# A change to a kernel

A Trainium2 kernel in raw Bass. Each change is traced through the code before it is run; then its result is given, and at the end why.

## The inputs

From the reference program:

~~~python
D_MODEL = 1024
BATCH = 1
SEQ = 256
DEPTH = 1
CHUNK = 64
EPS = 1e-6
GLA_HEADS = 4
GLA_DK = 128
GLA_DV = 128
GLA_LOWRANK = 16
GLA_TAU = 16.0
GLA_QK = GLA_HEADS * GLA_DK
GLA_V = GLA_HEADS * GLA_DV
SGU_GROUPS = 4
SGU_GROUP_DIM = 128
SGU_BLOCK = 128
SGU_W = SGU_GROUPS * SGU_GROUP_DIM
PEER_HEADS = 8
PEER_DKEY = 256
PEER_NKEYS = 128
PEER_TOPK = 16
PEER_EXPERTS = PEER_NKEYS * PEER_NKEYS
PEER_TOKEN_BLOCK = 128
IN_COLS = (GLA_QK, GLA_QK, GLA_V, GLA_V, GLA_LOWRANK, SGU_W, SGU_W, D_MODEL, D_MODEL)
IN_WIDTH = sum(IN_COLS)
GRID_W = 64
CTX_LEN = 256
RET_HEADS = 4
RET_DK = 256
RET_DV = 512
RET_CHUNK = 128
FOURIER_GROUPS = 4
FOURIER_DG = 256
D_FF = 2816
ROPE_BASE = 10000.0
N_MOD = 9
RET_QK = RET_HEADS * RET_DK
RET_V = RET_HEADS * RET_DV
FOURIER_W = FOURIER_GROUPS * FOURIER_DG
IN_COLS_2 = 2 * RET_QK + 2 * RET_V + FOURIER_W + 2 * D_MODEL
_drawn_inputs = setup_inputs
def setup_inputs(seed=0):
    out = dict(first_inputs(seed))
    for name, value in second_inputs(seed + 1).items():
        if name != "x":
            out[name + "_2"] = value
    return out
def setup_inputs(seed=0):
    import zlib
    import numpy as np
    out = dict(_drawn_inputs(seed))
    spreads = {}
    factors = {'gla_norm_g': 3.865,
     'sgu_ln_g': 6.014,
     'sgu_ln_b': 6.093,
     'sgu_b': 3.85,
     'final_g': 2.771,
     'c_ctx_2': 3.789,
     'b_ada_2': 3.154,
     'norm_ffn1_2': 8.0,
     'norm_mix_2': 8.0,
     'ret_gn_w_2': 25.823,
     'norm_ffn2_2': 31.095,
     'norm_final_2': 8.103}
    for name, (base, spread) in spreads.items():
        noise = np.random.default_rng([zlib.crc32(name.encode()), seed]).standard_normal(out[name].shape)
        drawn = base * np.exp(spread * noise) if base else spread * noise
        out[name] = __import__('jax').numpy.asarray(drawn.astype(out[name].dtype))
    for name, factor in factors.items():
        out[name] = (out[name] * factor).astype(out[name].dtype)
    return out
~~~

## The kernel

This version passes the check below. Parts that the changes do not touch are left out, as marked.

~~~python
import concourse.bass as bass
from concourse import mybir
from contextlib import ExitStack
F32 = mybir.dt.float32
F32R = mybir.dt.float32r
U32 = mybir.dt.uint32
ACT = mybir.ActivationFunctionType
ALU = mybir.AluOpType
AXX = mybir.AxisListType.X
P = 128
D = 1024
KB = D // P
T = 256
TT = T // P
EPS = 1e-6
HEADS = 4
CHUNK = 64
NCK = T // CHUNK
TAU = 16.0
PEER_HEADS, TOPK, NKEYS = 8, 16, 128
SLOTS = PEER_HEADS * TOPK
NEG = -3.0e38
FF = 2816 // P
RH, RV = 4, 512
N_MOD = 9
MODB = N_MOD * KB
PRE = 32
PRE_ROW = NKEYS - PRE
NE = NKEYS - PRE
UNITS = T // 8
ADA_UNITS = UNITS - 2
ORDER = [
# ... lines 33 to 53 left out
NCH = _n
COLS = {}
# ... lines 56 to 60 left out
NCOLS = _n
N_GLA, N_PEER, N_CTX1, N_FINAL, N_FFN1, N_MIX, N_CTXMIX, N_FFN2, N_LAST = range(9)
SPLIT_NORM = {n: i for i, n in enumerate((N_GLA, N_PEER, N_CTX1, N_FFN1, N_MIX, N_CTXMIX, N_FFN2))}
NORM_BANK = (4, 4, 3, 4, 4, 0, 4, 4, 0)
CTX_E = NE - 10
def ada_through(n):
    return min(MODB, (n + 1) * MODB // ADA_UNITS)
def at(first, step, it):
    return first if it is None else it * step + first
class Tally:
    def __init__(self, eng, sem, spacer=None):
        self.eng, self.sem, self.spacer, self.n, self.it, self.per = eng, sem, spacer, 0, None, 0
    def link(self, ins):
        self.n += 1
        ins.then_inc(self.sem, 1)
        self.eng.wait_ge(self.sem, at(self.n, self.per, self.it))
    def apart(self):
        self.eng.sem_inc(self.spacer, 1)
    def begin(self, it, per):
        self.it, self.per, self.start = it, per, self.n
    def end(self, rounds):
        assert self.n - self.start == self.per, (self.n - self.start, self.per)
        self.n = self.start + self.per * rounds
        self.it, self.per = None, 0
class Sems(dict):
    def __init__(self, nc, ctx):
        self.nc, self.ctx = nc, ctx
    def __missing__(self, name):
        self[name] = self.ctx.enter_context(self.nc.semaphore(name))
        return self[name]
def build(nc, a, out):
    ctx = ExitStack()
    with ctx:
        s = Sems(nc, ctx)
        base = 16512
        place = [0]
        def sb(name, shape, offset=None, dt=F32):
            size = 4
            for d in shape[1:]:
                size *= d
            if offset is None:
                offset = place[0]
            place[0] = offset + (size + 31) // 32 * 32
            return nc.alloc_sbuf_tensor_at(name, shape, dt, offset=base + offset)
        RAW = sb("RAW", [P, 4, 1024], 0)
        WH = sb("WH", [P, 4, 1024], dt=F32R)
        WL = sb("WL", [P, 4, 1024], dt=F32R)
        H = sb("H", [P, KB, T])
        XH = sb("XH", [P, KB, T], dt=F32R)
        XL = sb("XL", [P, KB, T], dt=F32R)
        AHP = place[0]
        AH = sb("AH", [P, 2, T], dt=F32R)
        AL = sb("AL", [P, 2, T], dt=F32R)
        REG = place[0]
        G = sb("G", [P, NKEYS, T])
        CL = sb("CL", [P, NCOLS])
        MOD = sb("MOD", [P, MODB, 2])
        SCG = sb("SCG", [P, 3, KB, 2])
        GH = sb("GH", [P, 2, KB, 2])
        ONES = sb("ONES", [P, P])
        IDP = sb("IDP", [P, P])
        EPSC = sb("EPSC", [P, 1])
        LGD = sb("LGD", [P, 4, 8])
        CS2 = sb("CS2", [P, KB, 2])
        CS = sb("CS", [P, KB, 32])
        SELM = sb("SELM", [P, 2])
        assert base + place[0] <= nc.sbuf_usable_end
        PROJ = sb("PROJ", [P, 28, T], REG)
        KT = sb("KT", [P, TT, 512])
        VT = sb("VT", [P, TT, 512])
        SV = sb("SV", [P, TT, 512])
        ALR = sb("ALR", [32, T])
        WA2 = sb("WA2", [17, 512])
        LG1 = sb("LG1", [P, TT, 512])
        LOGA = sb("LOGA", [P, TT, 512])
        EXS = sb("EXS", [P, TT, 512])
        ST = sb("ST", [P, NCK, HEADS * P])
        DEC = sb("DEC", [P, HEADS, NCK])
        OG = sb("OG", [P, HEADS, T])
# ... lines 140 to 142 left out
        RMS = sb("RMS", [P, T])
        UM = sb("UM", [P, P])
        BONES = sb("BONES", [P, 2])
        WST = sb("WST", [P, 4, P])
        BS = sb("BS", [1, 512])
        LNG = sb("LNG", [P, 512])
        LNB = sb("LNB", [P, 512])
        ST6 = sb("ST6", [P, TT, 6])
        MV = sb("MV", [P, TT, 2])
        TMPM = sb("TMPM", [P, 2, T])
        MG = sb("MG", [P, KB, T])
        KEEP = REG + 131072 - 8192
        assert place[0] <= KEEP
        K12T = sb("K12T", [P, 2, P], KEEP)
        QT = sb("QT", [P, 4, T])
        assert place[0] <= REG + 131072
        MH = sb("MH", [P, KB, T], REG + 28672, dt=F32R)
        ML = sb("ML", [P, KB, T], dt=F32R)
        SC = sb("SC", [P, 16, TT, NKEYS], REG)
        STG = sb("STG", [P, 2, 2, TT, NKEYS])
        STG2 = sb("STG2", [P, 2, 2, TT, NKEYS])
        V16 = sb("V16", [P, 2, 2, TT, TOPK])
        I16 = sb("I16", [P, 2, 2, TT, TOPK], dt=U32)
        assert place[0] <= REG + 28672
        CAND = sb("CAND", [P, 2, TT, TOPK, TOPK], REG + 28672)
        CAND2 = sb("CAND2", [P, 2, TT, TOPK, TOPK])
        CV = sb("CV", [P, 2, TT, TOPK])
        CI = sb("CI", [P, 2, TT, TOPK], dt=U32)
        VAL = sb("VAL", [P, TT, PEER_HEADS, TOPK])
        CIU = sb("CIU", [P, TT, PEER_HEADS, TOPK], dt=U32)
        IAU = sb("IAU", [P, 2, TT, PEER_HEADS, TOPK], dt=U32)
        IAF = sb("IAF", [P, 2, TT, PEER_HEADS, TOPK])
        IF = sb("IF", [P, 2, TT, PEER_HEADS, TOPK])
        EQ = sb("EQ", [P, PEER_HEADS, TOPK, TOPK])
        SEL = sb("SEL", [P, 3, TT, PEER_HEADS, TOPK])
        GSUM = sb("GSUM", [P, TT, PEER_HEADS])
        IOTA16 = sb("IOTA16", [P, TOPK])
        assert place[0] <= REG + PRE_ROW * 1024
        OJ = [sb("OJ0", [P, 8, P], 16384 + 3 * 4096), sb("OJ1", [P, 8, P], 16384)]
        OI = [sb("OI0", [P, 8, P], 32768 + 3 * 4096), sb("OI1", [P, 8, P], 32768)]
        MROW = sb("MROW", [P, 2, 512], 32768 + 2 * 4096)
        SLT = sb("SLT", [P, 3, T], AHP)
        IOTA = sb("IOTA", [P, P])
        assert place[0] <= REG
        HX = sb("HX", [P, KB, 2 * T], 57344)
        XH2 = sb("XH2", [P, KB * 2 * T], REG, dt=F32R)
        XL2 = sb("XL2", [P, KB * 2 * T], dt=F32R)
        R2 = place[0]
        HIDH = sb("HIDH", [P, FF, 2 * T], R2, dt=F32R)
        HIDL = sb("HIDL", [P, FF, 2 * T], dt=F32R)
        TA = sb("TA", [P, 2, 2 * T])
        HT = sb("HT", [P, 2, 2 * T])
        TMP16 = sb("TMP16", [P, KB, 2 * T], R2)
        RMS5 = sb("RMS5", [P, 2 * T])
        CTX = sb("CTX", [P, KB, T])
        POUT = sb("POUT", [P, TT, D], REG + 102400)
        assert place[0] <= REG + 131072
        YRH = sb("YRH", [P, 16, T], R2, dt=F32R)
        YRL = sb("YRL", [P, 16, T], dt=F32R)
        GS = sb("GS", [P, 16, T])
        R3 = place[0]
        QR = sb("QR", [P, 2, T])
        KR = sb("KR", [P, 2, 2 * T])
        VR = sb("VR", [P, 4, RV])
        SG = sb("SG", [P, 4, T])
        EF = sb("EF", [P, 4, T])
        EB = sb("EB", [P, 4, T])
        PT = sb("PT", [P, 4, T])
        ON = sb("ON", [P, TT, RV])
        YT = sb("YT", [P, 4, T])
        RT = sb("RT", [P, 4, T])
        MASK = sb("MASK", [P, 2, 2, T])
        ROPE = sb("ROPE", [P, 2, T])
        assert place[0] <= REG + 131072
        FT = sb("FT", [P, TT, D], R3)
        AB = sb("AB", [P, KB, 2 * T])
        DFTL = sb("DFTL", [P, TT, 2 * T])
        DFTD = sb("DFTD", [P, 2, 2, T])
        YFH = sb("YFH", [P, KB, T], dt=F32R)
        YFL = sb("YFL", [P, KB, T], dt=F32R)
        assert place[0] <= REG + 131072
        MG2 = sb("MG2", [P, KB, T], R3)
        TMP2 = sb("TMP2", [P, 2, T])
        DIST = sb("DIST", [P, 2, 4, T], 49152)
        IDENT2 = sb("IDENT2", [P, P], 73728)
        OST6 = sb("OST6", [P, TT, 6])
        OMV = sb("OMV", [P, TT, 2])
        assert place[0] <= REG
        ps = ctx.enter_context(nc.psum_tensor("ps", [P, 8, 512], F32))
        def col(name, k):
            return CL[:, COLS[name] + k:COLS[name] + k + 1]
        X_, C_ = slice(0, T), slice(T, 2 * T)
# ... lines 235 to 241 left out
        chunk_done = s["chunk_done"]
        ring_evac = s["ring_evac"]
        ADA, ADA_END = C0["ada"], C0["ada"] + MODB
        def split_index(c):
            return c if c < ADA else c - MODB
        U_ALR, U_FEAT = 3, 4
        U_BRANCH = U_FEAT + 28
        U_WOUT = U_BRANCH + 8
        U_WQ = U_WOUT + 8
        U_PRE = U_WQ + 16
        U_GATES = U_PRE + PRE
        U_PROJ = U_GATES + 16
        U_WOUT2 = U_PROJ + 8
        U_END = U_WOUT2 + 8
# ... lines 256 to 258 left out
            def load(slot, c, count=0):
                sp.dma_start(RAW[:, slot, :], a["wstream"][c]).then_inc(landed[slot], 16)
# ... lines 261 to 290 left out
        def _(pool):
# ... lines 292 to 296 left out
            pool.wait_ge(ring_evac, U_WOUT)
            pool.iota(IOTA16[:, :], [[1, TOPK]], 0, 0, allow_small_or_imprecise_dtypes=True).then_inc(s["iota_ready"], 1)
            pool.wait_ge(s["iota_ready"], 1)
            pool.iota(IOTA[:, :], [[1, P]], 0, 0, allow_small_or_imprecise_dtypes=True).then_inc(s["iota_ready"], 1)
            pool.wait_ge(s["pool_consts"], 4)
            pool.memset(CS[:, :, :], 0.0).then_inc(s["cs_zeroed"], 1)
# ... lines 303 to 321 left out
        def _(act):
            step = Tally(act, s["act_step"])
            def split_hi(c, it=None, n=0):
                slot = c % 4
                act.wait_ge(landed[slot], at(16 * (c // 4 + 1), 4 * n, it))
                if c >= 4:
                    act.wait_ge(chunk_done, at(c - 3, n, it))
                act.activation(WH[:, slot, :], RAW[:, slot, :], ACT.Copy).then_inc(hi_ready, 1)
            def norm_square(n, k, src, tmp):
                act.activation(tmp[:, k, :], src[:, k, :], ACT.Square).then_inc(s["norm_sq"], 1)
            def norm_root(n, rms):
                act.wait_ge(s["norm_sum"], n + 1)
                act.activation(rms, ps[:, NORM_BANK[n], 0:T], ACT.Sqrt, bias=EPSC[:, 0:1],
                               scale=1.0 / D).then_inc(s["norm_rms"], 1)
            def norm_round(n, k, tmp, xh, shift=None):
                act.wait_ge(s["norm_out"], n * KB + k + 1)
                if shift is None:
                    ins = act.activation(xh[:, k, :], tmp[:, k, :], ACT.Copy)
                else:
                    ins = act.activation(xh[:, k, :], tmp[:, k, :], ACT.Identity, bias=shift(k))
                ins.then_inc(s["norm_hi"], 1)
            def norm(n, src, tmp, rms, xh, ready, shift=None):
                for k in range(KB):
                    act.wait_ge(ready[0], ready[1](k))
                    norm_square(n, k, src, tmp)
                norm_root(n, rms)
                if xh is not None:
                    for k in range(KB):
                        norm_round(n, k, tmp, xh, shift)
# ... lines 351 to 359 left out
            for c in range(0, 13):
                split_hi(c + 2)
                if c in (4, 8, 12):
                    n = c // 4 - 1
                    act.wait_ge(chunk_done, c + 1)
                    act.activation((KT, VT, SV)[n][:, :, :], ps[:, 4 + 2 * (n % 2):6 + 2 * (n % 2), :],
                                   (ACT.Copy, ACT.Copy, ACT.Gelu_apprx_tanh)[n]).then_inc(s["tok_ready"], 1)
            def glu(round_):
                if round_ == 0:
# ... lines 369 to 380 left out
                elif round_ == 4:
                    act.wait_ge(s["o_ready"], 1)
                    o_ps = ps[:, 4:6, :].rearrange("p b (h t) -> p (b h) t", t=T)
                    act.activation(OG[:, :, :], o_ps, ACT.Copy, scale=float(P) ** -0.5).then_inc(s["og_ready"], 1)
                    act.activation(SQ2[:, :, :], o_ps, ACT.Square, scale=float(P) ** -0.5).then_inc(s["og_sq"], 1)
                elif round_ == 5:
# ... lines 387 to 389 left out
            for n, func in enumerate((ACT.Copy, ACT.Silu, ACT.Gelu_apprx_tanh) + 4 * (ACT.Sigmoid,)):
                for j in range(4):
# ... lines 392 to 397 left out
                    if n == 6 and j == 2:
                        act.wait_ge(s["ya_ready"], 1)
                        act.activation(MH[:, 0:4, :], OG[:, :, :], ACT.Copy).then_inc(s["y_hi"], 1)
            act.wait_ge(s["yb_ready"], 1)
            act.activation(MH[:, 4:8, :], PROJ[:, 8:12, :], ACT.Copy).then_inc(s["y_hi"], 1)
            def merged_hi(m):
                act.wait_ge(s["mg_ready"], m + 1)
                act.activation(XH[:, m, :], MG[:, m, :], ACT.Copy).then_inc(s["m_hi"], 1)
            for m in range(KB):
                split_hi(C0["branch"] + m + 2)
# ... lines 408 to 414 left out
            def query(c, j, it):
                act.wait_ge(chunk_done, at(c + 1, 4, it))
                act.wait_ge(s["scores_ready"], at(j + 1, 4, it))
                act.activation(QT[:, j, :], ps[:, (U_WQ + j) % 4, 0:T], ACT.Copy).then_inc(ring_evac, 1)
            def scores(i, j, it):
                act.wait_ge(s["scores_ready"], at(j + 5, 4, it) if it is not None else i + 5)
                dst = SC[:, bass.ds(it * 4 + j, 1), :, :] if it is not None else SC[:, i:i + 1, :, :]
                act.activation(dst, ps[:, 4 + j, 0:2 * P].rearrange("p (o a k) -> p o a k", o=1, a=TT),
                               ACT.Copy).then_inc(s["sc_ready"], 1)
            act.sem_inc(s["sc_ready"], 4)
            with act.Fori(0, 3) as it:
# ... lines 426 to 431 left out
            for j in range(4):
# ... lines 433 to 435 left out
                act.wait_ge(s["scores_ready"], 13 + j)
                act.activation(QT[:, j, :], ps[:, (U_WQ + j) % 4, 0:T], ACT.Copy).then_inc(ring_evac, 1)
                if j:
                    scores(11 + j, j - 1, None)
# ... lines 440 to 447 left out
            for i in range(PRE):
# ... lines 449 to 451 left out
                act.wait_ge(chunk_done, c + 1)
                act.activation(G[:, PRE_ROW + i, :], ps[:, (U_PRE + i) % 4, 0:T],
                               ACT.Gelu_apprx_tanh).then_inc(ring_evac, 1)
                if i == 20:
                    act.wait_ge(s["vals_ready"], 1)
                    act.activation(VAL[:, :, :, :], VAL[:, :, :, :], ACT.Exp).then_inc(s["val_exp"], 1)
                if i == PRE - 5:
                    act.wait_ge(s["slots_turned"], 1)
                    act.activation(SLT[:, 0:2, :], ps[:, 4, :].rearrange("p (a t) -> p a t", t=T), ACT.Copy)
                    act.activation(SLT[:, 2, :], ps[:, 5, 0:T], ACT.Copy).then_inc(s["slots_ready"], 1)
            act.sem_inc(s["g_ready"], 2)
            done = 0
            for n in range(UNITS):
                act.wait_ge(s["onehot_used"], n + 3)
                act.activation(G[:, 0:PRE_ROW, 8 * n:8 * n + 8],
                               ps[:, 2 * (n % 2):2 * (n % 2) + 2, :].rearrange("p b (t i) -> p i (b t)", t=4)[:, 0:PRE_ROW, :],
                               ACT.Copy).then_inc(s["g_ready"], 1)
                while done < MODB // 4 and ada_through(n) >= 4 * done + 4:
                    act.wait_ge(chunk_done, ADA + 4 * done + 4)
                    if done >= 2:
                        act.wait_ge(s["row_turned"], done - 1)
                    act.activation(MROW[:, done % 2, :], ps[:, 6 + done % 2, :], ACT.Copy).then_inc(s["mrow_ready"], 1)
                    done += 1
            PC = C0["peer"]
            PQ = PC + PRE
            def pre_hi(i, it=None):
                if it is not None or i >= 2:
                    act.wait_ge(chunk_done, at(PC + 2 + i - 2 + 1, 4, it))
                src = G[:, PRE_ROW + i, :] if it is None else G[:, bass.ds(it * 4 + (PRE_ROW + i), 1), :]
                dst = AH[:, i % 2, :] if it is None else AH[:, i % 2, :].unsqueeze(1)
                act.activation(dst, src, ACT.Copy).then_inc(s["a_hi"], 1)
            def expert_hi(e, it=None):
                act.wait_ge(s["gated_ready"], at(e + 1, 4, it))
                act.wait_ge(chunk_done, at(PQ + 3 + 2 * (e - 2) + 1, 8, it) if e >= 2 else PQ + e + 1)
                src = G[:, e, :] if it is None else G[:, bass.ds(it * 4 + e, 1), :]
                dst = AH[:, e % 2, :] if it is None else AH[:, e % 2, :].unsqueeze(1)
                act.activation(dst, src, ACT.Copy).then_inc(s["a_hi"], 1)
            for c in range(4):
                split_hi(PC + c)
            act.wait_ge(s["gm_ready"], UNITS + 2)
            pre_hi(0)
            act.wait_ge(chunk_done, PC + 1)
            act.activation(ps[:, 0, 0:T], ps[:, 0, 0:T], ACT.Gelu_apprx_tanh).then_inc(s["gelu_ready"], 1)
            split_hi(PC + 4)
            pre_hi(1)
            with act.Fori(0, PRE // 4 - 1) as it:
                for i in range(1, 5):
                    split_hi(PC + 4 + i, it, 4)
                    pre_hi(i + 1, it)
            for i in range(PRE - 3, PRE):
                split_hi(PC + 4 + i)
                if i < PRE - 1:
                    pre_hi(i + 1)
                else:
                    expert_hi(0)
            def pair(e, it=None):
                split_hi(PQ + 4 + 2 * e, it, 8)
                act.wait_ge(chunk_done, at(PQ + 2 * e + 1, 8, it) if e else PC + 2)
                act.activation(ps[:, (e + 1) % 4, 0:T], ps[:, (e + 1) % 4, 0:T],
                               ACT.Gelu_apprx_tanh).then_inc(s["gelu_ready"], 1)
                split_hi(PQ + 5 + 2 * e, it, 8)
                expert_hi(e + 1, it)
            for e in range(2):
                pair(e)
            with act.Fori(0, (CTX_E - 2) // 4) as it:
                for e in range(2, 6):
                    pair(e, it)
            tmp_c, xh_c = TMP16[:, :, C_], XH2_16[:, :, C_]
            for e in range(CTX_E, NE - 2):
                pair(e)
                i = e - CTX_E
                if i < 2:
                    act.wait_ge(s["ctx_early"], 16)
                    for k in range(4 * i, 4 * i + 4):
                        norm_square(N_CTX1, k, CTX, tmp_c)
                elif i == 2:
                    norm_root(N_CTX1, RMS5[:, C_])
                elif i in (5, 6):
                    for k in range(4 * (i - 5), 4 * (i - 5) + 4):
                        norm_round(N_CTX1, k, tmp_c, xh_c, lambda k: MOD[:, k, 1:2])
            split_hi(C0["up1"])
            act.wait_ge(chunk_done, PQ + 2 * (NE - 2) + 1)
            act.activation(ps[:, (NE - 1) % 4, 0:T], ps[:, (NE - 1) % 4, 0:T],
                           ACT.Gelu_apprx_tanh).then_inc(s["gelu_ready"], 1)
            expert_hi(NE - 1)
            split_hi(C0["up1"] + 1)
            act.wait_ge(chunk_done, C0["up1"])
            act.activation(POUT[:, 0, :].rearrange("p (h d) -> p h d", h=2), ps[:, 4:6, :], ACT.Copy).then_inc(s["pout_act"], 1)
            norm(N_FINAL, H, TMP16[:, :, X_], RMS5[:, X_], None, (s["peer_added"], lambda k: k // 2 + 1))
            split_hi(C0["up1"] + 2)
            split_hi(C0["up1"] + 3)
            def ffn(n, up, down, width):
                def up_block(f, i0, it=None, ahead=True):
                    c = up + 2 * (i0 + f)
                    if ahead:
                        split_hi(c + 2, it, 4)
                        split_hi(c + 3, it, 4)
                    act.wait_ge(chunk_done, at(c + 1, 4, it))
                    act.activation(TA[:, f, 0:width], ps[:, 2 * f, 0:width],
                                   ACT.Silu).then_inc(s["ffn_silu"], 1)
                    act.wait_ge(s["ffn_prod"], at(n * FF + i0 + f + 3, 2, it))
                    dst = HIDH[:, bass.ds(it * 2 + (i0 + f), 1), 0:width] if it is not None else HIDH[:, i0 + f:i0 + f + 1, 0:width]
                    act.activation(dst, HT[:, f, 0:width].unsqueeze(1), ACT.Copy).then_inc(s["ffn_hi"], 1)
                if n == 0:
                    up_block(0, 0, ahead=False)
                    up_block(1, 0)
                i0 = 0 if n else 2
# ... lines 559 to 584 left out
            HC = C0["heads"]
            act.wait_ge(s["tables_landed"], 64)
            with act.Fori(0, RH) as it:
# ... lines 588 to 594 left out
                act.wait_ge(s["qk_ready"], at(1, 1, it))
                act.activation(KR[:, :, T:2 * T], ps[:, 2:4, T:2 * T], ACT.Copy).then_inc(s["kctx_ready"], 1)
                for j in range(4, 8):
                    split_hi(HC + j + 2, it, 12)
                act.wait_ge(chunk_done, at(HC + 8, 12, it))
                act.activation(VR[:, :, :], ps[:, 4:8, :], ACT.Copy).then_inc(s["v_ready"], 1)
                for j in range(8, 12):
                    split_hi(HC + j + 2, it, 12)
# ... lines 603 to 610 left out
                act.wait_ge(s["yt_ready"], at(2, 1, it))
                act.activation(YRH[:, bass.ds(it * 4, 4), :], YT[:, :, :], ACT.Copy).then_inc(s["yr_hi"], 1)
            def gate(i, it=None):
                act.wait_ge(chunk_done, at(C0["gates"] + i + 1, 4, it))
                dst = GS[:, i:i + 1, :] if it is None else GS[:, bass.ds(it * 4 + i, 1), :]
                act.activation(dst, ps[:, (U_GATES + i) % 4, 0:T].unsqueeze(1), ACT.Sigmoid).then_inc(ring_evac, 1)
# ... lines 617 to 624 left out
            for c in range(8):
                split_hi(C0["four"] + c + 2)
                if c in (3, 7):
# ... lines 628 to 631 left out
                    act.activation(FT[:, :, n * 512:n * 512 + 512], ps[:, 4 + 2 * n:6 + 2 * n, :],
                                   ACT.Copy).then_inc(s["ft_ready"], 1)
            for n in range(KB):
                act.wait_ge(s["dft_tok"], n + 1)
                act.activation(AB[:, n, :], ps[:, 4 + n % 4, :], ACT.Copy).then_inc(s["ab_ready"], 1)
            act.wait_ge(s["dft_feat"], 1)
            act.activation(YFH[:, :, :], ps[:, 4:8, :].rearrange("p b (g t) -> p (b g) t", t=T),
                           ACT.Copy).then_inc(s["yf_hi"], 1)
            with act.Fori(0, 2) as it:
                for j in range(4):
# ... lines 642 to 644 left out
                    act.activation(XH2_8[:, bass.ds(it * 4 + j, 1), :], MG2[:, bass.ds(it * 4 + j, 1), :],
                                   ACT.Copy).then_inc(s["m2_hi"], 1)
            with act.Fori(0, 2) as it:
                for j in range(4):
# ... lines 649 to 654 left out
        def _(dve):
            step = Tally(dve, s["dve_step"], s["dve_spacer"])
            def split_lo(c, it=None, n=0):
                slot = c % 4
                dve.wait_ge(hi_ready, at(split_index(c) + 1, n, it))
                dve.tensor_tensor(WL[:, slot, :], RAW[:, slot, :], WH[:, slot, :].bitcast(F32),
                                  ALU.subtract).then_inc(lo_ready, 1)
            def norm_inverse(n, rms):
                dve.wait_ge(s["norm_rms"], n + 1)
                step.link(dve.reciprocal(rms, rms))
            def norm_scale(n, k, src, dst, rms, gain):
                dve.scalar_tensor_tensor(dst[:, k, :], src[:, k, :], gain(k), rms,
                                         ALU.mult, ALU.mult).then_inc(s["norm_out"], 1)
            def norm_rest(n, k, tmp, xh, xl, shift):
                dve.wait_ge(s["norm_hi"], SPLIT_NORM[n] * KB + k + 1)
                if shift is None:
                    ins = dve.tensor_tensor(xl[:, k, :], tmp[:, k, :], xh[:, k, :].bitcast(F32), ALU.subtract)
                else:
                    ins = dve.scalar_tensor_tensor(xl[:, k, :], tmp[:, k, :], shift(k), xh[:, k, :].bitcast(F32),
                                                   ALU.add, ALU.subtract)
                ins.then_inc(s["norm_lo"], 1)
            def norm(n, src, tmp, rms, xh, xl, gain, shift=None):
                norm_inverse(n, rms)
                for k in range(KB):
                    norm_scale(n, k, src, tmp, rms, gain)
                    if xh is not None and k:
                        norm_rest(n, k - 1, tmp, xh, xl, shift)
                if xh is not None:
                    norm_rest(n, KB - 1, tmp, xh, xl, shift)
# ... lines 684 to 767 left out
            def merged_lo(m):
                dve.wait_ge(s["m_hi"], m + 1)
                dve.tensor_tensor(XL[:, m, :], MG[:, m, :], XH[:, m, :].bitcast(F32),
                                  ALU.subtract).then_inc(s["m_lo"], 1)
            for m in range(KB):
# ... lines 773 to 776 left out
                dve.wait_ge(ring_evac, U_BRANCH + m + 1)
                dve.tensor_tensor(MG[:, m, :], TMPM[:, 0, :], TMPM[:, 1, :], ALU.add).then_inc(s["mg_ready"], 1)
                dve.wait_ge(s["mg_ready"], m + 1)
                if m:
                    merged_lo(m - 1)
            merged_lo(KB - 1)
            with dve.Fori(0, 2) as it:
                for j in range(4):
# ... lines 785 to 787 left out
                    dve.tensor_tensor(H[:, m, :], ps[:, (U_WOUT + j) % 4, 0:T].unsqueeze(1), H[:, m, :],
                                      ALU.add).then_inc(ring_evac, 1)
            norm(N_PEER, H, TMP8, RMS[:, :], XH, XL, lambda k: col("norm2", k))
            def top(part, first, heads, sc):
# ... lines 792 to 894 left out
            def onehots(n):
# ... lines 896 to 902 left out
                for t in range(8):
                    own = slice(8 * n + t, 8 * n + t + 1)
                    ins = dve.tensor_scalar(OI[q][:, t, :], IOTA[:, :], SLT[:, 0, own], SLT[:, 2, own],
                                            ALU.is_equal, ALU.mult)
                ins.then_inc(s["onehot_ready"], 1)
            def gated_rows(n):
                dve.wait_ge(s["g_ready"], n + 3)
                g = G[:, PRE_ROW:NKEYS, 8 * n:8 * n + 8]
                rows = ps[:, 2 * (n % 2):2 * (n % 2) + 2, :].rearrange("p b (t i) -> p i (b t)", t=4)
                dve.tensor_tensor(g, rows[:, PRE_ROW:NKEYS, :], g, ALU.mult).then_inc(s["gm_ready"], 1)
            dve.sem_inc(s["gm_ready"], 2)
            onehots(0)
# ... lines 915 to 919 left out
            PC = C0["peer"]
            dve.wait_ge(lo_ready, ADA)
            split_lo(PC)
            dve.wait_ge(s["row_turned"], MODB // 4)
            bada = CL[:, COLS["bada"]:COLS["bada"] + MODB].unsqueeze(2).to_broadcast([P, MODB, 2])
            step.link(dve.tensor_tensor(MOD[:, :, :], ps[:, 5, T:T + 2 * MODB].rearrange("p (m c) -> p m c", c=2),
                                        bada, ALU.add))
            dve.sem_inc(s["mod_ready"], 1)
            for c in range(1, 4):
                split_lo(PC + c)
            PQ = PC + PRE
            def expert(e, it=None):
                q = e % 4
                dve.wait_ge(s["gelu_ready"], at(e + 1, 4, it))
                g = G[:, e:e + 1, :] if it is None else G[:, bass.ds(it * 4 + e, 1), :]
                dve.tensor_tensor(g, ps[:, q, 0:T].unsqueeze(1), g, ALU.mult).then_inc(s["gated_ready"], 1)
            def row_lo(p, row, it=None):
                g = G[:, row:row + 1, :] if it is None else G[:, bass.ds(it * 4 + row, 1), :]
                dve.wait_ge(s["a_hi"], at(p + 1, 4, it))
                dve.tensor_tensor(AL[:, p % 2:p % 2 + 1, :], g, AH[:, p % 2:p % 2 + 1, :].bitcast(F32),
                                  ALU.subtract).then_inc(s["a_lo"], 1)
            def pre_lo(i, it=None):
                row_lo(i, PRE_ROW + i, it)
            def expert_lo(e, it=None):
                row_lo(PRE + e, e, it)
            pre_lo(0)
            for n, name in enumerate(("ffn1", "mix", "ffn2")):
                sc = MOD[:, 24 * n + 8:24 * n + 16, :]
                dve.scalar_tensor_tensor(SCG[:, n, :, :], sc, 1.0,
                                         CL[:, COLS[name]:COLS[name] + KB].unsqueeze(2).to_broadcast([P, KB, 2]),
                                         ALU.add, ALU.mult)
            dve.tensor_scalar(GH[:, 0, :, :], MOD[:, 16:24, :], 0.5, None, ALU.mult)
            step.link(dve.tensor_scalar(GH[:, 1, :, :], MOD[:, 64:72, :], 0.5, None, ALU.mult))
            split_lo(PC + 4)
            pre_lo(1)
            with dve.Fori(0, PRE // 4 - 1) as it:
                for i in range(1, 5):
                    split_lo(PC + 4 + i, it, 4)
                    pre_lo(i + 1, it)
            for i in range(PRE - 3, PRE):
                split_lo(PC + 4 + i)
                if i < PRE - 1:
                    pre_lo(i + 1)
            dve.wait_ge(s["g_ready"], UNITS + 2)
            expert(0)
            expert_lo(0)
            def pair(e, it=None):
                split_lo(PQ + 4 + 2 * e, it, 8)
                expert(e + 1, it)
                split_lo(PQ + 5 + 2 * e, it, 8)
                expert_lo(e + 1, it)
            for e in range(2):
                pair(e)
            with dve.Fori(0, (CTX_E - 2) // 4) as it:
                for e in range(2, 6):
                    pair(e, it)
            tmp_c = TMP16[:, :, C_]
            for e in range(CTX_E, NE - 2):
                pair(e)
                i = e - CTX_E
                if i == 3:
                    norm_inverse(N_CTX1, RMS5[:, C_])
                elif i in (4, 5):
                    for k in range(4 * (i - 4), 4 * (i - 4) + 4):
                        norm_scale(N_CTX1, k, CTX, tmp_c, RMS5[:, C_], lambda k: SCG[:, 0, k, 1:2])
                elif i in (6, 7):
                    for k in range(4 * (i - 6), 4 * (i - 6) + 4):
                        norm_rest(N_CTX1, k, tmp_c, XH2_16[:, :, C_], XL2_16[:, :, C_], lambda k: MOD[:, k, 1:2])
            split_lo(C0["up1"])
            expert(NE - 1)
            expert_lo(NE - 1)
            split_lo(C0["up1"] + 1)
            dve.sem_inc(s["ffn_prod"], 2)
            dve.wait_ge(chunk_done, C0["up1"])
            dve.tensor_copy(POUT[:, 1, :].rearrange("p (h d) -> p h d", h=2), ps[:, 6:8, :]).then_inc(s["pout_dve"], 1)
            dve.wait_ge(s["pout_turned"], 1)
            for b in range(4):
                hb = H[:, 2 * b:2 * b + 2, :]
                dve.tensor_tensor(hb, hb, ps[:, 4 + b, :].rearrange("p (g t) -> p g t", t=T),
                                  ALU.add).then_inc(s["peer_added"], 1)
            norm(N_FINAL, H, HX[:, :, X_], RMS5[:, X_], None, None, lambda k: col("final", k))
            split_lo(C0["up1"] + 2)
            split_lo(C0["up1"] + 3)
            def ffn(n, up, down, width):
                def up_block(f, i0, it=None, ahead=True):
                    c = up + 2 * (i0 + f)
                    if ahead:
                        split_lo(c + 2, it, 4)
                        split_lo(c + 3, it, 4)
                    dve.wait_ge(chunk_done, at(c + 2, 4, it))
                    dve.wait_ge(s["ffn_silu"], at(n * FF + i0 + f + 1, 2, it))
                    dve.tensor_tensor(HT[:, f, 0:width], TA[:, f, 0:width], ps[:, 2 * f + 1, 0:width],
                                      ALU.mult).then_inc(s["ffn_prod"], 1)
                    dve.wait_ge(s["ffn_hi"], at(n * FF + i0 + f + 1, 2, it))
                    b = slice(i0 + f, i0 + f + 1) if it is None else bass.ds(it * 2 + (i0 + f), 1)
                    dve.tensor_tensor(HIDL[:, b, 0:width], HT[:, f, 0:width].unsqueeze(1),
                                      HIDH[:, b, 0:width].bitcast(F32), ALU.subtract).then_inc(s["ffn_lo"], 1)
                if n == 0:
                    up_block(0, 0, ahead=False)
                    up_block(1, 0)
                i0 = 0 if n else 2
# ... lines 1021 to 1034 left out
                for m, half in order:
                    src = ps[:, m, half * T:half * T + T] if n == 0 else ps[:, 4 + m // 2, (m % 2) * T:(m % 2) * T + T]
                    dst = HX[:, m, half * T:half * T + T]
                    ins = dve.scalar_tensor_tensor(dst, src, GH[:, n, m, half:half + 1], dst, ALU.mult, ALU.add)
                    if (m, half) != (0, 1):
                        ins.then_inc(s["hx_ready"], 1)
# ... lines 1041 to 1049 left out
            HC = C0["heads"]
# ... lines 1051 to 1117 left out
            with dve.Fori(0, 2) as it:
                for j in range(4):
# ... lines 1120 to 1128 left out
                    dve.tensor_tensor(MG2[:, m, :], TMP2[:, 0:1, :], TMP2[:, 1:2, :],
                                      ALU.add).then_inc(s["mg2_ready"], 1)
                    dve.wait_ge(s["m2_hi"], at(j + 1, 4, it))
                    dve.tensor_tensor(XL2_8[:, m, :], MG2[:, m, :], XH2_8[:, m, :].bitcast(F32),
                                      ALU.subtract).then_inc(s["m2_lo"], 1)
            with dve.Fori(0, 2) as it:
                for j in range(4):
# ... lines 1136 to 1138 left out
                    dve.scalar_tensor_tensor(HX[:, m, 0:T], ps[:, (U_WOUT2 + j) % 4, 0:T].unsqueeze(1),
                                             MOD[:, bass.ds(it * 4 + (40 + j), 1), 0], HX[:, m, 0:T],
                                             ALU.mult, ALU.add).then_inc(ring_evac, 1)
            norm(N_FFN2, HX[:, :, X_], TMP16[:, :, X_], RMS5[:, X_], XH2_8, XL2_8,
                 lambda k: SCG[:, 2, k, 0:1], lambda k: MOD[:, 48 + k, 0:1])
# ... lines 1144 to 1146 left out
        def _(pe):
            def split_ready(c, it=None, n=0):
                pe.wait_ge(lo_ready, at(split_index(c) + 1, n, it))
            def bank_free(u, it=None, n=4):
                if u >= 4:
                    pe.wait_ge(ring_evac, at(u - 3, n, it))
            def product(dst, wh, wl, xh, xl, start, stop, check=True):
                pe.matmul(dst, wh, xh, start=start, stop=False, skip_group_check=not check)
                pe.matmul(dst, wh, xl, start=False, stop=False, skip_group_check=not check)
                return pe.matmul(dst, wl, xh, start=False, stop=stop, skip_group_check=not check)
            def feature_chunk(c, dst, xh, xl, it=None, n=0, k0=0, start=True, stop=True, norm=None, parts=None,
                              done=True):
                split_ready(c, it, n)
                slot = c % 4
                for k in range(KB):
                    if norm is not None:
                        pe.wait_ge(s["norm_lo"], SPLIT_NORM[norm] * KB + k + 1)
                    if parts is not None:
                        pe.wait_ge(parts, k + 1)
                    w = slice(k * P, k * P + P)
                    ins = product(dst, WH[:, slot, w], WL[:, slot, w], xh[:, k0 + k, :], xl[:, k0 + k, :],
                                  start and k == 0, stop and k == KB - 1)
                if done:
                    ins.then_inc(chunk_done, 1)
# ... lines 1171 to 1183 left out
            def norm_sum(n, tmp):
                for k in range(KB):
                    pe.wait_ge(s["norm_sq"], n * KB + k + 1)
                    ins = pe.matmul(ps[:, NORM_BANK[n], 0:T], ONES[:, :], tmp[:, k, :], start=(k == 0), stop=(k == KB - 1))
                ins.then_inc(s["norm_sum"], 1)
# ... lines 1189 to 1270 left out
            def scores(j, it):
                pe.wait_ge(ring_evac, at(U_WQ + j + 1, 4, it))
                pe.wait_ge(s["sc_ready"], at(j + 1, 4, it))
                for tt in range(TT):
                    ins = pe.matmul(ps[:, 4 + j, tt * P:tt * P + P], QT[:, j, tt * P:tt * P + P], K12T[:, j % 2, :],
                                    start=True, stop=True)
                ins.then_inc(s["scores_ready"], 1)
            pe.sem_inc(s["scores_ready"], 4)
            with pe.Fori(0, 4) as it:
                for j in range(4):
                    bank_free(U_WQ + j, it)
                    feature_chunk(C0["wq"] + j, ps[:, (U_WQ + j) % 4, 0:T], XH, XL, it, 4, norm=None if j else N_PEER)
                    if j:
                        scores(j - 1, it)
                scores(3, it)
            def pre_up(i, it=None):
                bank_free(U_PRE + i, it)
                feature_chunk(C0["pre"] + i, ps[:, (U_PRE + i) % 4, 0:T], XH, XL, it, 4)
            with pe.Fori(0, PRE // 4 - 1) as it:
                for i in range(4):
# ... lines 1291 to 1300 left out
            def mod_chunk(i):
                c, bank = ADA + i, 6 + (i // 4) % 2
                pe.wait_ge(landed[c % 4], 16 * (c // 4 + 1))
                for kk in range(2):
                    k = 2 * (i % 4) + kk
                    rows = slice(32 * (k % 4), 32 * (k % 4) + 32)
                    ins = pe.matmul(ps[rows, bank, :], CS[:, k, :], RAW[:, c % 4, kk * 512:kk * 512 + 512],
                                    start=(k < 4), stop=(k >= 4))
                ins.then_inc(chunk_done, 1)
            def turn_row(g):
                pe.wait_ge(s["mrow_ready"], g + 1)
                for i in range(4):
                    m = T + 2 * (4 * g + i)
                    ins = pe.matmul(ps[:, 5, m:m + 2], MROW[:, g % 2, i * P:i * P + P], SELM[:, :], start=True, stop=True)
                ins.then_inc(s["row_turned"], 1)
                return ins
            pe.wait_ge(s["cs_ready"], 1)
            pe.wait_ge(s["const_landed"], 16 * 12)
            pe.wait_ge(ring_evac, U_GATES)
            pe.sem_inc(s["onehot_used"], 2)
            done = 0
            for n in range(UNITS):
                q = n % 2
                pe.wait_ge(s["onehot_ready"], n + 1)
                pe.wait_ge(s["g_ready"], n + 1)
                pe.wait_ge(s["gm_ready"], n + 1)
                for t in range(8):
                    ins = pe.matmul(ps[:, 2 * q + t // 4, (t % 4) * P:(t % 4) * P + P], OJ[q][:, t, :], OI[q][:, t, :],
                                    start=True, stop=True)
                ins.then_inc(s["onehot_used"], 1)
                while done < ada_through(n):
                    if done >= 8 and done % 4 == 0:
                        pe.wait_ge(s["mrow_ready"], done // 4 - 1)
                    mod_chunk(done)
                    done += 1
                    if done >= 6 and done % 4 == 2:
                        turn_row(done // 4 - 1)
            turn_row(MODB // 4 - 1)
            PC = C0["peer"]
            def up(e, c, it=None):
                feature_chunk(c, ps[:, e % 4, 0:T], XH, XL, it, 8)
            def down(e, p, c, it=None, n=8, first=False, last=False):
                split_ready(c, it, n)
                pe.wait_ge(s["a_lo"], at(p + 1, 4, it))
                for tt in range(TT):
                    for half in range(2):
                        t, d = slice(tt * P, tt * P + P), slice(half * 512, half * 512 + 512)
                        dst = ps[:, 4 + 2 * tt + half, :]
                        pe.matmul(dst, AH[:, e % 2, t], WH[:, c % 4, d], start=first, stop=False)
                        pe.matmul(dst, AL[:, e % 2, t], WH[:, c % 4, d], start=False, stop=False)
                        ins = pe.matmul(dst, AH[:, e % 2, t], WL[:, c % 4, d], start=False, stop=last)
                ins.then_inc(chunk_done, 1)
            PQ = PC + PRE
            pe.wait_ge(s["g_ready"], UNITS + 2)
            pe.wait_ge(s["gm_ready"], UNITS + 2)
            up(0, PC)
            up(1, PC + 1)
            pe.wait_ge(s["mod_ready"], 1)
            down(0, 0, PC + 2, first=True)
            with pe.Fori(0, PRE // 4 - 1) as it:
                for i in range(1, 5):
                    down(i, i, PC + 2 + i, it, 4)
            for i in range(PRE - 3, PRE):
                down(i, i, PC + 2 + i)
            def pair(e, it=None):
                if e >= 2:
                    pe.wait_ge(s["gated_ready"], at(e - 1, 4, it))
                up(e + 2, PQ + 2 + 2 * e, it)
                down(e, PRE + e, PQ + 3 + 2 * e, it)
            for e in range(2):
                pair(e)
            with pe.Fori(0, (CTX_E - 2) // 4) as it:
                for e in range(2, 6):
                    pair(e, it)
            for e in range(CTX_E, NE - 2):
                if e == CTX_E + 3:
                    pe.wait_ge(s["norm_rms"], N_CTX1 + 1)
                pair(e)
                if e == CTX_E + 1:
                    norm_sum(N_CTX1, TMP16[:, :, C_])
            down(NE - 2, NKEYS - 2, C0["up1"] - 2)
            down(NE - 1, NKEYS - 1, C0["up1"] - 1, last=True)
            def context_up(j):
                split_ready(C0["up1"] + j)
                for k in range(KB):
                    w = slice(k * P, k * P + P)
                    product(ps[:, j, C_], WH[:, (C0["up1"] + j) % 4, w], WL[:, (C0["up1"] + j) % 4, w],
                            XH2_16[:, k, C_], XL2_16[:, k, C_], k == 0, k == KB - 1)
            pe.wait_ge(s["ffn_prod"], 2)
            pe.wait_ge(s["norm_lo"], (SPLIT_NORM[N_CTX1] + 1) * KB)
            context_up(0)
            pe.wait_ge(s["pout_act"], 1)
# ... lines 1393 to 1403 left out
            def ffn(n, upc, downc, width, xh, xl):
# ... lines 1405 to 1413 left out
                pe.wait_ge(s["ffn_lo"], FF * (n + 1))
                def hidden(c, k, it=None, step_=4, first=False, last=False):
                    split_ready(c, it, step_)
                    kk = slice(k, k + 1) if it is None else bass.ds(it * 4 + k, 1)
                    for m in range(KB):
                        w = slice(m * P, m * P + P)
                        if width > T:
                            dst, opens = ps[:, m, :].unsqueeze(1), True
                        else:
                            dst, opens = ps[:, 4 + m // 2, (m % 2) * T:(m % 2) * T + T].unsqueeze(1), m % 2 == 0
                        ins = product(dst, WH[:, c % 4, w], WL[:, c % 4, w], HIDH[:, kk, 0:width], HIDL[:, kk, 0:width],
                                      first and opens, last, check=False)
                    ins.then_inc(chunk_done, 1)
                hidden(downc, 0, first=True)
                with pe.Fori(0, 5) as it:
                    for j in range(4):
                        hidden(downc + 1 + j, 1 + j, it)
                hidden(downc + 21, 21, last=True)
            ffn(0, C0["up1"], C0["down1"], 2 * T, XH2_16, XL2_16)
            norm_sum(N_MIX, TMP16[:, :, X_])
            pe.wait_ge(s["hx_ready"], 2 * KB - 1)
            norm_sum(N_CTXMIX, TMP16[:, :, C_])
            HC = C0["heads"]
            pe.sem_inc(s["pv_ready"], 1)
            def gate(i, it=None):
                bank_free(U_GATES + i, it)
                feature_chunk(C0["gates"] + i, ps[:, (U_GATES + i) % 4, 0:T], XH2_16[:, :, 0:T], XL2_16[:, :, 0:T], it, 4)
            def head(it, first=False, last=False):
                pe.wait_ge(s["sg_ready"], it + 1)
                if first:
# ... lines 1444 to 1534 left out
    def features(w):
        k, n = w.shape
        return w.reshape(k // P, P, n // P, P).transpose(2, 1, 0, 3).reshape(n // P, P, -1)
    def tokens(w):
        return w.reshape(4, 2, P, 512).transpose(0, 2, 1, 3).reshape(4, P, 1024)
    def vec(v):
        return v.reshape(-1, P).T
# ... lines 1542 to 1548 left out
    up = features(x["peer_u"][0].T)
# ... lines 1550 to 1558 left out
    def ffn(w13, w2):
        f = features(w13).reshape(2, FF, P, 1024).transpose(1, 0, 2, 3).reshape(2 * FF, P, 1024)
        return [f, w2.reshape(FF, P, D)]
# ... lines 1562 to 1575 left out
    def acts(v):
        return v.T.reshape(KB, P, T).transpose(1, 0, 2)
# ... lines 1578 to 1614 left out
def kernel(**inputs):
# ... lines 1616 to 1621 left out
    for n, v in laid.items():
        arrays[f"in_{n}"] = v
        args[n] = nc.dram_tensor(f"in_{n}", v.shape, mybir.dt.from_np(v.dtype), kind="ExternalInput").ap()
    out = nc.dram_tensor("out_0", (P, KB, T), F32, kind="ExternalOutput").ap()
# ... lines 1626 to 1630 left out
~~~

## The check

Each version is built for the chip and then run in the instruction-level simulator with its race detector on. The run must end, and the outputs must be finite and agree with the reference within bounds. A version can fail by a data race, a semaphore race, a deadlock, NaN or inf, wrong values, a read of memory that it has not written, or a refusal by the build. The simulator fills memory that was never written with NaN and refuses most reads of bytes that still belong to an earlier tile.

## Change 1, to the kernel above

~~~diff
--- before.py
+++ after.py
@@ -108,6 +108,7 @@
         H = sb("H", [P, KB, T])
         XH = sb("XH", [P, KB, T], dt=F32R)
         XL = sb("XL", [P, KB, T], dt=F32R)
+        XHL = sb("XHL", [P, 2, KB, T], place[0] - 2 * KB * T * 4, dt=F32R)
         AHP = place[0]
         AH = sb("AH", [P, 2, T], dt=F32R)
         AL = sb("AL", [P, 2, T], dt=F32R)
@@ -195,6 +196,7 @@
         TMP16 = sb("TMP16", [P, KB, 2 * T], R2)
         RMS5 = sb("RMS5", [P, 2 * T])
         CTX = sb("CTX", [P, KB, T])
+        UT = sb("UT", [P, 2, T], REG + PRE_ROW * 1024)
         POUT = sb("POUT", [P, TT, D], REG + 102400)
         assert place[0] <= REG + 131072
         YRH = sb("YRH", [P, 16, T], R2, dt=F32R)
@@ -504,9 +506,17 @@
                     pre_hi(i + 1)
                 else:
                     expert_hi(0)
+            def up_rest(e, it=None):
+                act.wait_ge(chunk_done, at(PQ + 2 * (e - 1) + 1, 8, it))
+                act.activation(UT[:, e % 2, :], ps[:, e % 4, T:2 * T], ACT.Copy).then_inc(s["up_half"], 1)
             def pair(e, it=None):
+                if e:
+                    up_rest(e + 1, it)
                 split_hi(PQ + 4 + 2 * e, it, 8)
-                act.wait_ge(chunk_done, at(PQ + 2 * e + 1, 8, it) if e else PC + 2)
+                if e:
+                    act.wait_ge(s["up_sum"], at(e, 4, it))
+                else:
+                    act.wait_ge(chunk_done, PC + 2)
                 act.activation(ps[:, (e + 1) % 4, 0:T], ps[:, (e + 1) % 4, 0:T],
                                ACT.Gelu_apprx_tanh).then_inc(s["gelu_ready"], 1)
                 split_hi(PQ + 5 + 2 * e, it, 8)
@@ -529,8 +539,9 @@
                 elif i in (5, 6):
                     for k in range(4 * (i - 5), 4 * (i - 5) + 4):
                         norm_round(N_CTX1, k, tmp_c, xh_c, lambda k: MOD[:, k, 1:2])
+            up_rest(NE - 1)
             split_hi(C0["up1"])
-            act.wait_ge(chunk_done, PQ + 2 * (NE - 2) + 1)
+            act.wait_ge(s["up_sum"], NE - 2)
             act.activation(ps[:, (NE - 1) % 4, 0:T], ps[:, (NE - 1) % 4, 0:T],
                            ACT.Gelu_apprx_tanh).then_inc(s["gelu_ready"], 1)
             expert_hi(NE - 1)
@@ -963,7 +974,12 @@
             dve.wait_ge(s["g_ready"], UNITS + 2)
             expert(0)
             expert_lo(0)
+            def up_sum(e, it=None):
+                dve.wait_ge(s["up_half"], at(e - 1, 4, it))
+                dve.tensor_tensor(ps[:, e % 4, 0:T], ps[:, e % 4, 0:T], UT[:, e % 2, :], ALU.add).then_inc(s["up_sum"], 1)
             def pair(e, it=None):
+                if e:
+                    up_sum(e + 1, it)
                 split_lo(PQ + 4 + 2 * e, it, 8)
                 expert(e + 1, it)
                 split_lo(PQ + 5 + 2 * e, it, 8)
@@ -985,6 +1001,7 @@
                 elif i in (6, 7):
                     for k in range(4 * (i - 6), 4 * (i - 6) + 4):
                         norm_rest(N_CTX1, k, tmp_c, XH2_16[:, :, C_], XL2_16[:, :, C_], lambda k: MOD[:, k, 1:2])
+            up_sum(NE - 1)
             split_lo(C0["up1"])
             expert(NE - 1)
             expert_lo(NE - 1)
@@ -1339,6 +1356,16 @@
             PC = C0["peer"]
             def up(e, c, it=None):
                 feature_chunk(c, ps[:, e % 4, 0:T], XH, XL, it, 8)
+            def up_wide(e, c, it=None):
+                split_ready(c, it, 8)
+                both = ps[:, e % 4, :].rearrange("p (a t) -> p a t", a=2)
+                for k in range(KB):
+                    w = slice(k * P, k * P + P)
+                    pe.matmul(both, WH[:, c % 4, w], XHL[:, :, k, :], start=(k == 0), stop=(k == KB - 1),
+                              skip_group_check=True)
+                    ins = pe.matmul(ps[:, e % 4, 0:T], WL[:, c % 4, w], XH[:, k, :], start=False, stop=(k == KB - 1),
+                                    skip_group_check=True)
+                ins.then_inc(chunk_done, 1)
             def down(e, p, c, it=None, n=8, first=False, last=False):
                 split_ready(c, it, n)
                 pe.wait_ge(s["a_lo"], at(p + 1, 4, it))
@@ -1365,7 +1392,7 @@
             def pair(e, it=None):
                 if e >= 2:
                     pe.wait_ge(s["gated_ready"], at(e - 1, 4, it))
-                up(e + 2, PQ + 2 + 2 * e, it)
+                up_wide(e + 2, PQ + 2 + 2 * e, it)
                 down(e, PRE + e, PQ + 3 + 2 * e, it)
             for e in range(2):
                 pair(e)
~~~

### Trace

1. Hunks in order.
- `XHL`: F32R name [P,2,KB,T] placed at `place[0] - 16384`.
- `UT`: [P,2,T] at `REG + PRE_ROW * 1024`, between `CTX` and `POUT`.
- ACT: adds `up_rest` (reads `ps[:, e % 4, T:2 * T]`, writes `UT`, increments `up_half`). In `pair`, for e≥1, the `chunk_done` wait before Gelu becomes an `up_sum` wait.
- ACT tail: `up_rest(NE - 1)` and a wait for `up_sum` 94.
- DVE: adds `up_sum` (`ps` low half += `UT`), in `pair` for e≥1.
- DVE tail: `up_sum(NE - 1)`.
- PE: adds `up_wide`, a 512-wide matmul of WH on `XHL` plus a 256-wide matmul of WL on `XH`.
- PE `pair`: calls `up_wide` for experts 2..95.

2. Where does `XHL` land? RAW, WH and WL end at 49152, H at 57344, XH at 65536, XL at 73728. The offset is 73728 − 16384 = 57344, the start of XH. Its size is 2·8·256·4 = 16384, so `place[0]` returns to 73728 and AHP is unchanged. `XHL[:, 0, k, :]` is `XH[:, k, :]`; `XHL[:, 1, k, :]` starts 8192 bytes later and is `XL[:, k, :]`. The bytes are written under XH and XL by `norm(N_PEER, ...)`. PE already waited for that norm's `norm_lo` in the query chunk with `norm=None if j else N_PEER`. HX also begins at 57344, but its final-norm write follows `pout_turned` and `peer_added`, after the last up. Both source tensors are F32R, so the bytes have the right form. Whether a builder check follows producers by name rather than by address is not printed; a little doubt stays there.

3. Does `UT` overwrite live data? It covers REG+98304 to REG+100352, which is G rows 96 and 97, the first two precomputed rows. CTX ends at REG+59392 and POUT starts at REG+102400. The first write is `up_rest(2)` in `pair(1)`, after `chunk_done` PQ+3. PE's `down(0)` and `down(1)` for the precomputed rows come before that count, and each waited for `a_lo`, which DVE raises after reading the row. ACT read both rows earlier through `pre_hi`, and `a_hi` precedes `a_lo`. Rows 96 and 97 are therefore dead. The expert rows stop at 95. HIDL later covers these bytes, but DVE writes it in `ffn`, after `up_sum(95)` has been consumed through gelu and gating. `POUT` has an explicit offset, so nothing moves.

4. Is `up_wide` a legal matmul? The output is 2×256 fp32, exactly one 2 KiB bank. The moving access has steps 2048 and 1 with 512 elements in all, the limit the Trainium skill gives in its TensorE page. The stationary operand is 128 columns. Dimension 0 alone carries the partitions.

5. Are the sums right? At k=0 `start=True` clears the whole bank's bits and writes all 512 columns. The WL matmul follows with `start=False`, so it adds to columns 0:T. For k=1..7 both accumulate. At k=7 the wide matmul has `stop=True`, then WL adds once more. The PSUM page of the Trainium skill says `last_mm` behaves like no flag, and both calls skip the group check. The low half is WH·XH + WL·XH, the high half WH·XL. Their sum is the three terms of `product`. No second start intervenes in the bank before the last read.

6. Do the `chunk_done` counts match? Up e uses chunk PQ+2+2(e−2), giving count PQ+2(e−1)+1. Expert 2: chunk PQ+2, count PQ+3, and `up_rest(2)` waits for PQ+3. In the loop's first trip, e=2: `up_rest(3)` waits PQ+5, chunk PQ+4. Trip it=10 adds 80, ten trips of eight chunks: expert 43 is chunk PQ+84, count PQ+85. Last: expert 95 is chunk PQ+188, count PQ+189. The increment is on the last WL matmul, and matmuls complete in program order.

7. Do the new semaphore counts match? `up_rest(e)` raises `up_half` to e−1; `up_sum(e)` waits for e−1 and raises `up_sum` to e−1. ACT's `pair(e)` waits for `up_sum` e, the value after expert e+1. Expert 2: 1 and 1. Loop first trip e=2: 2 and 2. Trip 10, e=2: 42 for expert 43. The loop ends at e=85 with 21 trips. Tail: expert 95 gives 94, equal to `NE - 2`. One engine alone increments each semaphore, and each next increment comes after the waiter has moved on through gelu or the sum.

8. Can `UT[:, e % 2, :]` be overwritten before DVE reads it? `up_rest(e)` reuses the slot of e−2. ACT's preceding `pair(e-2)` waited for `up_sum` e−2, so `up_sum(e-1)` had completed, and e−2 before it. For experts 2 and 3 there is no previous `UT` reader. Closed.

9. Who holds bank e%4? PE finishes (`chunk_done`), ACT reads the high half, DVE adds after `up_half`, ACT runs Gelu after `up_sum`, DVE gates after `gelu_ready`. PE's next write to it, up e+4 in `pair(e+2)`, waits for `gated_ready` e+1, which means expert e is gated. The ACT high-half read is earlier in this same chain. The first wide writes, banks 2 and 3, follow `g_ready` and `gm_ready` UNITS+2. The downs use banks 4–7. No overlap on a bank remains.

10. Does the context norm collide? `norm_sum(N_CTX1)` writes bank 3 after PE `pair(87)`. Its `down(87)` waited for `a_lo` of expert 87, so bank 3 had been gated. Expert 89 is in bank 1 and expert 90 in bank 2. Up 91, the next in bank 3, is issued in `pair(89)`, behind `norm_rms`, which ACT raises once it has read the bank. Clearing the wider zone harms nothing.

11. Could the earlier placement deadlock? ACT `pair(e)` first waits for chunk count PQ+2e+1; the following `split_hi(PQ+4+2e)` waits for the same PQ+2e+1. That count needs chunk PQ+2e, split by both engines in `pair(e-2)`, and down e−2, whose `expert_lo(e-2)` is in `pair(e-3)`. For e=1 the needed chunk PQ+2 was split in the pre tail, i=30. DVE's `up_sum(e+1)` stands after `pair(e-1)`, whose gelu and `a_hi` ACT issued in its own `pair(e-1)`. PE's stop before `pair(89)` needs `norm_root` after ACT `pair(88)`; that pair needs only PQ+177 and PQ+178, made in PE `pair(87)`. At the tail, `split_hi(C0["up1"])` already needs PQ+189. Every wait is met.

12. Are the new vector and scalar operands legal? `up_sum` has one PSUM tensor input and one SBUF input, and writes fp32 to PSUM, inside the PSUM page's rules. The in-place low half is the same region element for element. `up_rest` reads fp32 PSUM and writes SBUF. Experts 0 and 1 stay narrow; Gelu on expert 1 still waits for PC+2 and needs no sum.

13. Weighing: no fault follows from the printed lines. The riskiest new access is the read through `XHL`, closed in address by `place[0] - 2 * KB * T * 4` and in time by the `norm_lo` waits. The reuse of G rows 96 and 97 is closed by `pe.wait_ge(s["a_lo"], ...)` before `chunk_done`. The forecast is a pass.

Verdict before the run: it passes the check (chance of passing: 88 in 100).

### Result

The version read memory that it had not written, or went out of bounds.

~~~text
RuntimeError: Attempt to read data for sbuf tensor XHL_55 (id: 12) accessed memory that's potentially conflicting with
  - XH_53 (line 104, 
~~~

## Trying a fix

The message refuses a read through XHL_55, id 12, and names XH_53, allocated at line 104, as the conflicting owner; it is cut there. The change allocates `XHL` at 73728 - 16384 = 57344, over XH and XL. `norm(N_PEER, ...)` writes those bytes as XH and XL, nothing writes XHL, and `up_wide` reads `XHL[:, :, k, :]`. Equal addresses and the `norm_lo` waits do not make one tensor own the bytes; step 2 only left this as a doubt. The added `XHL` allocation set it off. The repair must give writers and readers one allocation. Making XH and XL slices of XHL covers every writer at once and keeps the wide matmul. UT needs no such repair: ACT writes and DVE reads it under its own name.

~~~diff
--- before.py
+++ after.py
@@ -107,7 +107,7 @@
         WL = sb("WL", [P, 4, 1024], dt=F32R)
         H = sb("H", [P, KB, T])
-        XH = sb("XH", [P, KB, T], dt=F32R)
-        XL = sb("XL", [P, KB, T], dt=F32R)
-        XHL = sb("XHL", [P, 2, KB, T], place[0] - 2 * KB * T * 4, dt=F32R)
+        XHL = sb("XHL", [P, 2, KB, T], dt=F32R)
+        XH = XHL[:, 0, :, :]
+        XL = XHL[:, 1, :, :]
         AHP = place[0]
         AH = sb("AH", [P, 2, T], dt=F32R)
~~~

XHL now owns 57344 to 73728, and the peer norm writes both halves through it, so `up_wide` reads bytes of its own tensor. AHP stays 73728. Printed uses index XH and XL in three dimensions, which slices allow; a left-out use that needs a tensor handle is a small risk. Behind the refusal, the first runs of the UT chain and the 512-wide sum could still show a fault, but their counts and bank order recount cleanly. Chance of passing: 87 in 100.

The patched version passed the check.

The pass confirms that one allocation ends the refused read, and the `UT` chain and the 512-wide sum ran with it. The addresses, instructions and waits are unchanged, so the patch quiets an ownership check while the program moves the same data; the patched version was not run on a chip. It gives up nothing of the change and adds no order. No printed line shows another place to mend.

## Why change 1 failed

The rule that decides is the stated check's: most reads of bytes that still belong to another tile are refused, and the matmul read through `XHL` is one of them. The simulator settles this by the tensor through which the bytes were written, so for most reads an overlapping allocation with no writer of its own has nothing that may be read.

Before the change, `up` passed `XH` and `XL` to `feature_chunk`, the same names through which the norm had written. `HX` also lies over those bytes, but `up` does not read through it.

By the code, the checker alone objects. The bytes are right, and `pe.wait_ge(s["norm_lo"], ...)` in the first query chunk precedes every `up_wide`. The failing version on a chip was not run.

The trace in hindsight. Step 2 went wrong in its weighing. It found the exact overlap, then closed on address and `norm_lo` timing, and left a check by name as a little doubt. The check's own text already says that most reads of bytes still belonging to an earlier tile are refused.

Step 13 repeated the error by calling the `XHL` read "closed in address".

The contrast was in the same change. `UT`, placed over `G` rows 96 and 97, is written by `up_rest` under its own name before DVE reads it.

The counts that carry the new chain hold on recount: `chunk_done` PQ+3 for expert 2, PQ+189 for expert 95, and `up_sum` 94 at the tail. The patched version passed with them untouched, and no second fault showed.

To carry over. When a change allocates a second tensor name over live SBUF bytes, find, before each read through that new name, a write of the bytes read through the same name, with none through the old name in between; for most reads, correct addresses and waits alone do not satisfy this simulator, while views of one allocation do.
